# A change to a kernel

A Trainium2 kernel in raw Bass. Each change is traced through the code before it is run; then its result is given, and at the end why.

## The inputs

From the reference program:

~~~python
D_MODEL = 1024
BATCH = 1
SEQ = 512
DEPTH = 1
GRID_W = 64
CTX_LEN = 256
DN_HEADS = 4
DN_DK = 128
DN_DV = 128
DN_QK = DN_HEADS * DN_DK
DN_WIDTH = DN_HEADS * DN_DV
DN_CONV_DIM = 2 * DN_QK + DN_WIDTH
SHORT_CONV = 7
CHUNK = 64
CF_CH = 512
CF_K = 31
D_MIX = DN_WIDTH + CF_CH
OFF_Z = DN_CONV_DIM
OFF_BA = OFF_Z + DN_WIDTH
OFF_CF = OFF_BA + 4 * DN_HEADS
D_IN = OFF_CF + 2 * CF_CH
N_EXPERTS = 64
TOP_K = 6
N_GROUPS = 8
TOPK_GROUPS = 4
D_EXPERT = 256
D_SHARED = 256
ROUTED_SCALE = 2.5
MOE_BLOCK = 128
EPS = 1e-6
SSM_GROUP = 16
SSM_WIDTH = D_MODEL // 2
SSM_GROUPS = SSM_WIDTH // SSM_GROUP
SSM_STATE = 64
CONV_WIDTH = D_MODEL
CONV_K = 3
D_FF = 4 * D_MODEL
NORM_EPS = 1e-6
DT_MIN = 1e-3
DT_MAX = 1e-1
SPLIT_SIZES = (SSM_WIDTH, CONV_WIDTH, CONV_WIDTH, CONV_WIDTH, D_MODEL, D_MODEL)
IN_COLS = sum(SPLIT_SIZES)
SPLIT_POINTS = tuple(int(v) for v in np.cumsum(SPLIT_SIZES)[:-1])
_drawn_inputs = setup_inputs
def setup_inputs(seed=0):
    out = dict(first_inputs(seed))
    for name, value in second_inputs(seed + 1).items():
        if name != "x":
            out[name + "_2"] = value
    return out
def setup_inputs(seed=0):
    import zlib
    import numpy as np
    out = dict(_drawn_inputs(seed))
    spreads = {}
    factors = {'c_ctx': 3.91,
     'cf_ln_g': 2.912,
     'cf_ln_b': 3.62,
     'norm_mix_g_2': 3.038,
     'b_in_2': 3.031,
     'lam_re_2': 64.0,
     'lam_im_2': 38.272,
     'log_dt_2': 39.616,
     'ssm_b_re_2': 54.24,
     'ssm_b_im_2': 54.4,
     'ssm_c_re_2': 54.728,
     'ssm_c_im_2': 53.432,
     'conv_b_2': 24.565,
     'norm_mlp_g_2': 12.962,
     'norm_final_g_2': 8.083,
     'ssm_d_2': 8.0}
    for name, (base, spread) in spreads.items():
        noise = np.random.default_rng([zlib.crc32(name.encode()), seed]).standard_normal(out[name].shape)
        drawn = base * np.exp(spread * noise) if base else spread * noise
        out[name] = jnp.asarray(drawn.astype(out[name].dtype))
    for name, factor in factors.items():
        out[name] = (out[name] * factor).astype(out[name].dtype)
    return out
~~~

## The kernel

This version passes the check below. Parts that the changes do not touch are left out, as marked.

~~~python
import concourse.bass as bass
from concourse import mybir
from contextlib import ExitStack
F32 = mybir.dt.float32
U32 = mybir.dt.uint32
I32 = mybir.dt.int32
ALU = mybir.AluOpType
ACT = mybir.ActivationFunctionType
AX = mybir.AxisListType
P = 128
D = 1024
KD = D // P
T_X, T_C = 512, 256
NT_X, NT_C = T_X // P, T_C // P
# ... lines 15 to 18 left out
CONV_K = 7
PAD = CONV_K // 2
LC = T_C + PAD + T_X
CF_K = 31
CF_ROWS, CF_W = 8, 64
EPS = 1e-6
LEVELS = [2, 4, 8, 16, 32]
N_EXP, TOP_K, N_GRP, GRP, KEEP_GRP = 64, 6, 8, 8, 4
F_EXP = 256
# ... lines 28 to 30 left out
EXPW = KD * 2 * F_EXP + 2 * D
# ... lines 32 to 53 left out
def build(nc, a, out, h2d, yd):
    ctx = ExitStack()
    with ctx:
# ... lines 57 to 59 left out
        def S(name):
            if name not in sems:
                sems[name] = nc.alloc_semaphore(f"{PHASES[phase[0]]}_{name}")
            return sems[name]
        top = [0]
        def at(off, n):
            assert off + n <= 53184, (off, n)
            top[0] = max(top[0], off + n)
            return arena[:, off:off + n]
        bank = [ctx.enter_context(nc.psum_tensor(f"bank{i}", [P, 512], F32)) for i in range(8)]
# ... lines 70 to 85 left out
        modrow = at(o, 4 * D).rearrange("p (r d) -> p r d", r=4)
# ... lines 87 to 93 left out
        ident = at(o, P); o += P
        ones = at(o, P); o += P
        upto = at(o, 2 * P).rearrange("p (d c) -> p d c", d=2); o += 2 * P
        lvl = at(o, 2 * 6 * P).rearrange("p (d l c) -> p d l c", d=2, l=6); o += 12 * P
# ... lines 98 to 102 left out
        for off, n in free:
# ... lines 104 to 140 left out
        xr = at(o, NT_X * D).rearrange("p (t d) -> p t d", t=NT_X)
# ... lines 142 to 161 left out
        def bc(ap, shape):
            return ap.to_broadcast(shape)
# ... lines 164 to 174 left out
        with nc.Block() as block:
# ... lines 176 to 561 left out
            def _(dve):
                count = {}
                def link(ins, signal="dve_chain"):
                    count[signal] = count.get(signal, 0) + 1
                    ins.then_inc(S(signal), 1)
                    dve.wait_ge(S(signal), count[signal])
# ... lines 568 to 645 left out
                for t in range(NT):
# ... lines 647 to 658 left out
                    ins = dve.tensor_tensor(h4(kn[:, t, :]), h4(bank[1][:, :]), bc(r3[:, 0, :, :], [P, 4, P]), ALU.mult)
                    if t >= NT_C:
                        ins = dve.tensor_tensor(h4(qn[:, t - NT_C, :]), h4(bank[0][:, :]), bc(r3[:, 1, :, :], [P, 4, P]), ALU.mult)
# ... lines 662 to 665 left out
                for p in range(6):
                    both = [(l, d, t) for l, (d, t) in enumerate(PAIRS[p])]
                    for l, d, t in both:
# ... lines 669 to 683 left out
                        for c in range(2):
                            r = slice(CHUNK * c, CHUNK * c + CHUNK)
                            i = CHUNK * c + last
                            ins = dve.tensor_copy(kdl[l][r], h4(L["lt"])[r, :, i:i + 1])
# ... lines 688 to 758 left out
                for n in range(8):
                    half, t = n // 4, n % 4
# ... lines 761 to 765 left out
                    dve.tensor_tensor(xr[:, t, cs_], xr[:, t, cs_], gtmp[n % 2], ALU.add).then_inc(S("xmid"), 1)
            @block.gpsimd
            def _(pool):
# ... lines 769 to 771 left out
                pool.memset(lvl.rearrange("p d l c -> p (d l c)"), 1.0).then_inc(S("ident"), 1)
                pool.wait_ge(S("ident"), 1)
                pool.affine_select(out=ident, in_=ident, compare_op=ALU.not_equal, fill=1.0, base=0, pattern=[[-1, P]],
                                   channel_multiplier=1).then_inc(S("ident"), 1)
                nm = [0]
                def keep(ap, op, base, pattern, cm):
                    pool.affine_select(out=ap, in_=ap, compare_op=op, fill=0.0, base=base, pattern=pattern,
                                       channel_multiplier=cm).then_inc(S("mk"), 1)
                    nm[0] += 1
                    pool.wait_ge(S("mk"), nm[0])
                for d in range(2):
# ... lines 783 to 789 left out
                    for l, s in enumerate([1] + LEVELS):
                        m = lvl[:, d, l, :]
                        nb = P // (2 * s)
# ... lines 793 to 805 left out
                for p in range(6):
                    both = [(l, d, t) for l, (d, t) in enumerate(PAIRS[p])]
                    for l, d, t in both:
# ... lines 809 to 811 left out
                        pool.tensor_tensor(h4(L["ct"]), bc(upto[:, d:d + 1, :], [P, 4, P]),
                                           bc(gg[:, t, d, :].rearrange("p (h o) -> p h o", o=1), [P, 4, P]), ALU.mult).then_inc(S(f"ug{l}"), 1)
# ... lines 814 to 827 left out
                        pool.tensor_tensor(h4(L["kd"]), h4(kn[:, t, :]), bc(kdl[l], [P, 4, P]), ALU.mult).then_inc(S(f"kd{l}"), 1)
                    for n in range(5):
                        for l, d, t in both:
                            L = lane[l]
                            pool.wait_ge(S(f"lt{l}"), p + 1)
                            if n >= 1:
# ... lines 834 to 871 stand in the diff
        ra = [at(RT + 256 * i, 256) for i in range(20)]
        rsm = [at(RT + 5120 + 32 * i, 32) for i in range(32)]
        sqj = [at(tmpA + D * i, D) for i in range(2)]
        BIG = 1.0e30
        def w(eng, name, val):
            if val is None or isinstance(val, int) and val <= 0:
                return
# ... lines 879 to 885 stand in the diff
                body(i)
            return n
        def load_moe(sp):
            sp.dma_start(gffn, a["rows"][ROWS["g_ffn"][0]:ROWS["g_ffn"][0] + D].partition_broadcast(P)).then_inc(S("gffn_in"), 16)
            sp.dma_start(cols2, a["cols2"]).then_inc(S("cols2_in"), 16)
            sp.dma_start(w_sh, a["wsh"]).then_inc(S("wsh_in"), 16)
            sp.dma_start(rbias, a["rows"][16:16 + N_EXP].partition_broadcast(P)).then_inc(S("rb_in"), 16)
# ... lines 893 to 923 stand in the diff
                    pe.wait_ge(S("h2"), 4)
                if k >= 4:
                    pe.wait_ge(S("h2T"), k - 3)
                for t in range(NT_X):
                    mm = pe.transpose(bank[k % 4][:, t * P:(t + 1) * P], h2[:, t, k * P:(k + 1) * P], ident)
# ... lines 929 to 931 left out
            rw = col2("router_w", 0, KD * N_EXP).rearrange("p (k c) -> p k c", k=KD)
# ... lines 933 to 938 left out
            wg = w_sh[:, 0:GUW].rearrange("p (k c) -> p k c", k=KD)
# ... lines 940 to 943 left out
            pe.wait_ge(S("mask"), 1)
            pe.wait_ge(S("tri"), 1)
            pe.wait_ge(S("th"), 1)
            for t in range(NT_X):
                for t2 in range(t):
                    pe.matmul(bank[4][:, t * N_EXP:(t + 1) * N_EXP], ones, ra[8][:, t2 * N_EXP:(t2 + 1) * N_EXP],
                              start=(t2 == 0), stop=False)
# ... lines 951 to 968 stand in the diff
                if u >= 3:
                    pe.wait_ge(S("shx"), u - 2)
                for k in range(2):
# ... lines 972 to 1040 stand in the diff
                    act.wait_ge(S("hss"), t - 1)
                act.activation(sqj[t % 2], xr[:, t, :], ACT.Square, accum_out=hss[:, t:t + 1]).then_inc(S("hss"), 1)
            act.wait_ge(S("hss"), 4)
            act.activation(hrt, hss, ACT.Sqrt, scale=1.0 / D, bias=eps1).then_inc(S("hrt"), 1)
            for k in range(KD):
                act.wait_ge(S("h2T_mm"), k + 1)
                act.activation(h2T[:, k, :], bank[k % 4][:, :], ACT.Copy).then_inc(S("h2T"), 1)
            act.wait_ge(S("lg_mm"), 1)
            act.wait_ge(S("hrt"), 1)
            act.activation(ra[0], bank[4][:, 0:256], ACT.Tanh, scale=0.5).then_inc(S("th"), 1)
# ... lines 1051 to 1077 stand in the diff
                count[signal] = count.get(signal, 0) + 1
                ins.then_inc(S(signal), 1)
                dve.wait_ge(S(signal), count[signal])
            dve.wait_ge(S("gffn_in"), 16)
            link(dve.tensor_scalar(modrow[:, 2, :], modrow[:, 2, :], 1.0, None, ALU.add))
            link(dve.tensor_tensor(modrow[:, 2, :], modrow[:, 2, :], gffn, ALU.mult))
            dve.wait_ge(S("hrt"), 1)
            link(dve.reciprocal(hrs, hrt))
            for t in range(NT_X):
                link(dve.scalar_tensor_tensor(out=h2[:, t, :], in0=xr[:, t, :], scalar=hrs[:, t:t + 1], in1=modrow[:, 2, :],
                                              op0=ALU.mult, op1=ALU.mult))
                dve.tensor_tensor(h2[:, t, :], h2[:, t, :], modrow[:, 1, :], ALU.add).then_inc(S("h2"), 1)
# ... lines 1090 to 1097 stand in the diff
            dve.memset(seg64, 1.0)
            link(dve.memset(seg8, 1.0))
            dve.memset(seg64.rearrange("p (t e) -> p t e", t=4)[:, :, 0:1], 0.0)
            link(dve.memset(seg8.rearrange("p (t e) -> p t e", t=4)[:, :, 0:1], 0.0))
            def v4(ap):
                return ap.rearrange("p (t e) -> p t e", t=4)
            def choose(val, m8, k, seg, gt, eq, cnt, cum, n):
# ... lines 1105 to 1118 left out
            for g in range(32):
                ins = dve.max(m8[:, g, :], sel[:, 8 * g:8 * g + 8])
# ... lines 1121 to 1123 left out
            for t in range(4):
                ins = dve.max(rsm[2][:, 8 * t:8 * t + 8], gs[:, 8 * t:8 * t + 8])
# ... lines 1126 to 1131 left out
            for t in range(4):
                ins = dve.max(rsm[8][:, 8 * t:8 * t + 8], ra[5][:, 64 * t:64 * t + 64])
            link(ins)
            choose(ra[5], rsm[8], TOP_K, seg64, ra[8], ra[7], rsm[9][:, 0:4], ra[9], N_EXP)
            mask = ra[8]
            dve.engine_nop().then_inc(S("mask"), 1)
            link(dve.tensor_tensor(ra[10], sc, mask, ALU.mult))
            dve.tensor_reduce(rsm[10][:, 0:4], v4(ra[10]), AX.X, ALU.add)
# ... lines 1140 to 1191 stand in the diff
                dve.wait_ge(S("sdn_mm"), u + 1)
                if u >= 1:
                    dve.wait_ge(S("shx2"), u)
                dve.tensor_tensor(xg[0][:, 0:512], bank[5 + u % 3][:, :], modrow[:, 3, c_], ALU.mult).then_inc(S("shx"), 1)
# ... lines 1196 to 1258 stand in the diff
            pool.affine_select(out=tri, in_=tri, compare_op=ALU.is_ge, fill=0.0, base=0, pattern=[[1, P]],
# ... lines 1260 to 1289 stand in the diff
            def _(sp):
                load_moe(sp)
# ... lines 1292 to 1344 left out
        with nc.Block() as block:
            @block.sync
            def _(sp):
# ... lines 1348 to 1357 left out
                sp.dma_start(growf, a["rows"][r0:r0 + D].partition_broadcast(P)).then_inc(S("gf_in"), 16)
# ... lines 1359 to 1361 left out
                for n in range(1, len(CHUNKS2)):
# ... lines 1363 to 1366 left out
                    if kind == "t" and j == 0:
                        sp.wait_ge(S("xmid2"), NT_X)
                        r1 = ROWS["g_final2"][0]
                        sp.dma_start(growf, a["rows"][r1:r1 + D].partition_broadcast(P)).then_inc(S("gf2_in"), 16)
                for t in range(NT_X):
                    sp.wait_ge(S("final"), t + 1)
                    sp.dma_start(out[t * P:(t + 1) * P, :], xr[:, t, :]).then_inc(S("out"), 16)
# ... lines 1374 to 1562 left out
                def link(ins, signal="dve_link"):
                    count[signal] = count.get(signal, 0) + 1
                    ins.then_inc(S(signal), 1)
                    dve.wait_ge(S(signal), count[signal])
# ... lines 1567 to 1619 left out
                dve.tensor_tensor(c["ei"], c["mag"], c["sn"], ALU.mult)
# ... lines 1621 to 1719 left out
                def link(ins):
                    links[0] += 1
                    ins.then_inc(S("pool_link"), 1)
                    pool.wait_ge(S("pool_link"), links[0])
# ... lines 1724 to 1835 left out
    h2d = nc.dram_tensor("h2_rows", (T_X, D), F32, kind="Internal").ap()
    yd = nc.dram_tensor("expert_rows", (T_X * TOP_K, D), F32, kind="Internal").ap()
# ... lines 1838 to 1840 left out
~~~

## The check

Each version is built for the chip and then run in the instruction-level simulator with its race detector on. The run must end, and the outputs must be finite and agree with the reference within bounds. A version can fail by a data race, a semaphore race, a deadlock, NaN or inf, wrong values, a read of memory that it has not written, or a refusal by the build. The simulator fills memory that was never written with NaN and refuses most reads of bytes that still belong to an earlier tile. The race detector takes semaphore waits and drains, with what follows from them, as order. Queue order serves between TensorE's matmuls and transposes, except in the row-tile case below; on another engine it does not order a compute instruction's write after an earlier compute instruction's read, whatever the distance. It also counts as data races, when nothing orders them, two engines on one PSUM bank and 32-partition quadrant, reads included; two matmuls from different row tiles of one tiling mode into one bank and quadrant; and two Pool instructions in which different Q7 cores both read or both write the same 16 partitions, the cores being counted from each operand's start partition. A wait on an engine's compute instruction covers its earlier compute instructions. Most reads of SBUF or PSUM bytes last written under another tensor's name are refused, padding included.

## Change 1, to the kernel above

~~~diff
--- before.py
+++ after.py
@@ -834,38 +834,43 @@
                                 pool.wait_ge(S(f"t1_mm{l}"), 5 * p + n)
                             pool.tensor_tensor(h4(L["ct"]), h4(L["lt"]), bc(lvl[:, d, n + 1:n + 2, :], [P, 4, P]), ALU.mult).then_inc(S(f"ct{l}"), 1)
         end_phase()
-        NCOL = 96
-        ITEM_RING = 3
-        BASE_GROUPS = N_EXP // ITEM_RING + 1
+        GROUP = 3
+        G_MIN, G_MAX = 22, 47
+        NCOL = GROUP * (G_MAX + 1)
         GUW = KD * 2 * F_EXP
-        slot = [at(EXPW * i, EXPW) for i in range(ITEM_RING)]
+        HALF = P // 2
+        slot = [at(EXPW * i, EXPW) for i in range(GROUP)]
         w_sh = at(RING * WCH + KD * (T_C + T_X), EXPW)
-        xg = [at(24576 + D * i, D) for i in range(ITEM_RING)]
+        xg = [at(24576 + D * i, D) for i in range(2)]
+        PL = 24576 + 2 * D
         MB = TB + N_COLS2
-        xgT = [at(MB + D * i, D).rearrange("p (k c) -> p k c", k=KD) for i in range(ITEM_RING)]
+        xgT = [at(MB + D * i, D).rearrange("p (k c) -> p k c", k=KD) for i in range(2)]
         sgl = at(MB, 1024).rearrange("p (m c) -> p m c", m=2)
         hs = at(MB + 1024, 1024).rearrange("p (m c) -> p m c", m=2)
+        posx = at(MB + 2048, 4 * NCOL).rearrange("p (t n) -> p t n", t=NT_X)
+        ei = at(MB + 2048 + 4 * NCOL, NCOL).bitcast(I32)
         oh = at(MB + 3072, 512).rearrange("p (t c) -> p t c", t=NT_X)
         ag = at(MB + 3584, F_EXP)
         aa = at(MB + 3840, F_EXP)
         aT = at(MB + 4096, F_EXP).rearrange("p (m c) -> p m c", m=2)
-        yb = [at(24576 + 3108 + 4096 + D * i, D) for i in range(ITEM_RING)]
-        posx = at(MB + 4352, 4 * NCOL).rearrange("p (t n) -> p t n", t=NT_X)
+        item_i = at(MB + 4352, NCOL).bitcast(I32)
+        item_f = at(MB + 4496, NCOL)
+        pair_f = at(PL, NCOL)
+        yb = [at(31780 + D * i, D) for i in range(2)]
         iof = at(MB + 4736, P)
-        ei = at(MB + 4864, NCOL).bitcast(I32)
         io_i = at(MB + 4960, P).bitcast(I32)
         cnt_i = at(MB + 5088, 2).bitcast(I32)
-        idx = [at(MB + 5090 + 2 * i, 2).bitcast(U32) for i in range(ITEM_RING)]
-        wsl = [at(MB + 5096 + i, 1) for i in range(ITEM_RING)]
-        sidx = [at(MB + 5150 + i, 1).bitcast(U32) for i in range(ITEM_RING)]
-        ve = at(MB + 5100, 16).rearrange("p (t v) -> p t v", t=NT_X)
+        gidx = [at(MB + 5090 + i, 1).bitcast(U32) for i in range(2)]
+        staged = [at(MB + 5092 + 2 * i, 2) for i in range(2)]
+        sidx = [at(MB + 5096 + i, 1).bitcast(U32) for i in range(2)]
+        wsl = [at(MB + 5098 + i, 1) for i in range(2)]
+        ve = at(PL + 160, 20).rearrange("p (t v) -> p t v", t=NT_X)
         tokf = at(MB + 5116, 4)
         tok6 = at(MB + 5120, 4)
         jp = at(MB + 5124, 1)
-        jp1 = at(MB + 5125, 1)
         tk_i = at(MB + 5126, 4).bitcast(I32)
         hss, hrt, hrs = at(MB + 5130, 4), at(MB + 5134, 4), at(MB + 5138, 4)
-        vx = lvl.rearrange("p d l c -> p (d l c)").rearrange("p (t n v) -> p t n v", t=NT_X, v=4)
+        vx = at(44953, NT_X * NCOL * 2).rearrange("p (t n v) -> p t n v", t=NT_X, v=2)
         tri = upto[:, 0, :]
         rbias = upto[:, 1, 0:N_EXP]
         RT = tmpA
@@ -879,7 +884,7 @@
             eng.wait_ge(S(name), val)
         def groups(eng, body):
             w(eng, "plan", 1)
-            n = eng.value_load(cnt_i[0:1, 0:1], min_val=0, max_val=8) + BASE_GROUPS
+            n = eng.value_load(cnt_i[0:1, 0:1], min_val=0, max_val=G_MAX - G_MIN) + G_MIN
             body(0)
             body(1)
             with eng.Fori(2, n) as i:
@@ -893,31 +898,45 @@
             for t in range(NT_X):
                 sp.wait_ge(S("h2"), t + 1)
                 sp.dma_start(h2d[t * P:(t + 1) * P, :], h2[:, t, :]).then_inc(S("h2_out"), 16)
-            def item(i, s):
-                n = i * ITEM_RING + s
-                e = n if isinstance(n, int) else sp.value_load(ei[0:1, bass.ds(n, 1)], min_val=0, max_val=N_EXP - 1)
-                src = a["wexp"][e] if isinstance(n, int) else a["wexp"][bass.ds(e, 1), :, :].rearrange("o p c -> p (o c)")
-                w(sp, "gu_mm", n - 2)
+            def weights(i, s):
+                if isinstance(i, int) and i == 0 and s == 0:
+                    return a["wexp"][0]
+                n = i * GROUP + s
+                e = sp.value_load(ei[0:1, n:n + 1] if isinstance(n, int) else ei[0:1, bass.ds(n, 1)], min_val=0, max_val=N_EXP - 1)
+                return a["wexp"][bass.ds(e, 1), :, :].rearrange("o p c -> p (o c)")
+            def gate_up(i, s):
+                src = weights(i, s)
+                w(sp, "gu_mm", 2 * i - 1 if s == 0 else 2 * i)
                 sp.dma_start(slot[s][:, 0:GUW], src[:, 0:GUW]).then_inc(S(f"wg{s}"), 16)
-                w(sp, "dn_mm", n - 2)
+            def downs(i, s):
+                src = weights(i, s)
+                w(sp, "dn_mm", 2 * i - 1 if s == 0 else 2 * i)
                 sp.dma_start(slot[s][:, GUW:], src[:, GUW:]).then_inc(S(f"wd{s}"), 16)
             def body(i):
-                for s in range(ITEM_RING):
-                    item(i, s)
-            item(0, 0)
-            item(0, 1)
+                gate_up(i, 0)
+                downs(i - 1, 1)
+                downs(i - 1, 2)
+                gate_up(i, 1)
+                gate_up(i, 2)
+                downs(i, 0)
+            gate_up(0, 0)
+            downs(0, 0)
             sp.wait_ge(S("plan"), 1)
-            item(0, 2)
-            n = sp.value_load(cnt_i[0:1, 0:1], min_val=0, max_val=8) + BASE_GROUPS
-            with sp.Fori(1, n) as i:
+            gate_up(0, 1)
+            gate_up(0, 2)
+            body(1)
+            n = sp.value_load(cnt_i[0:1, 0:1], min_val=0, max_val=G_MAX - G_MIN) + G_MIN
+            with sp.Fori(2, n) as i:
                 body(i)
+            downs(n - 1, 1)
+            downs(n - 1, 2)
             for t in range(NT_X):
                 if t == 0:
                     sp.wait_ge(S("scattered"), 1)
                     sp.wait_ge(S("moe_pe"), 1)
-                if t >= ITEM_RING:
-                    sp.wait_ge(S("comb"), t - ITEM_RING + 1)
-                sp.dma_start(slot[t % ITEM_RING], yd[t * P * TOP_K:(t + 1) * P * TOP_K, :].rearrange("(p k) d -> p (k d)", k=TOP_K)).then_inc(S(f"yd_in{t % ITEM_RING}"), 16)
+                if t >= GROUP:
+                    sp.wait_ge(S("comb"), t - GROUP + 1)
+                sp.dma_start(slot[t % GROUP], yd[t * P * TOP_K:(t + 1) * P * TOP_K, :].rearrange("(p k) d -> p (k d)", k=TOP_K)).then_inc(S(f"yd_in{t % GROUP}"), 16)
         def moe_pe(pe):
             for k in range(KD):
                 if k == 0:
@@ -951,18 +970,19 @@
                 pe.matmul(bank[4][:, t * N_EXP:(t + 1) * N_EXP], tri, ra[8][:, t * N_EXP:(t + 1) * N_EXP],
                           start=(t == 0), stop=True)
             for t in range(NT_X):
-                mm = pe.matmul(bank[4][:, 256:256 + N_EXP], ones, ra[8][:, t * N_EXP:(t + 1) * N_EXP], start=(t == 0), stop=(t == 3))
+                pe.matmul(bank[4][:, 256:256 + N_EXP], ones, ra[8][:, t * N_EXP:(t + 1) * N_EXP], start=(t == 0), stop=(t == 3))
+            for t in range(NT_X):
+                mm = pe.matmul(bank[4][0:N_EXP, 320:321], ra[8][:, t * N_EXP:(t + 1) * N_EXP], ones[:, 0:1], start=(t == 0), stop=(t == 3))
             mm.then_inc(S("cum_mm"), 1)
             pe.wait_ge(S("hs"), 2)
-            pe.wait_ge(S("over"), 1)
-            pe.transpose(bank[0][0:N_EXP, 0:P], ra[12][:, 0:N_EXP], ident)
-            pe.matmul(bank[0][:, 128:256], ra[13][:, 0:P], ident, start=True, stop=True)
-            mm = pe.matmul(bank[0][:, 256:384], ra[13][:, P:2 * P], ident, start=True, stop=True)
-            mm.then_inc(S("tr_mm"), 1)
-            for c, arr in enumerate((posx[:, :, 0:N_EXP], vx[:, :, 0:N_EXP, 1], vx[:, :, 0:N_EXP, 2])):
+            for c, arr in enumerate((ra[7], ra[11], ra[10])):
+                if c == 0:
+                    pe.wait_ge(S("vals"), 1)
+                if c == 2:
+                    pe.wait_ge(S("weights"), 1)
                 for t in range(NT_X):
-                    mm = pe.transpose(bank[1 + c][0:N_EXP, t * P:(t + 1) * P], arr[:, t, :], ident)
-            mm.then_inc(S("tr_mm"), 1)
+                    mm = pe.transpose(bank[1 + c][0:N_EXP, t * P:(t + 1) * P], arr[:, t * N_EXP:(t + 1) * N_EXP], ident)
+                mm.then_inc(S("tr_mm"), 1)
             wd = w_sh[:, GUW:].rearrange("p (k c) -> p k c", k=2)
             for u in range(8):
                 t, half = u // 2, u % 2
@@ -972,69 +992,94 @@
                     mm = pe.matmul(bank[5 + u % 3][:, :], hs[:, k, t * P:(t + 1) * P], wd[:, k, half * 512:half * 512 + 512],
                                    start=(k == 0), stop=(k == 1))
                 mm.then_inc(S("sdn_mm"), 1)
-            pe.wait_ge(S("trc"), 4)
-            for c in range(3):
-                for t in range(NT_X):
-                    mm = pe.matmul(bank[4][:, (c * 4 + t) * 32:(c * 4 + t + 1) * 32], trT[c][0:N_EXP, t * P:(t + 1) * P],
-                                   selT[0:N_EXP, 0:32], start=True, stop=True)
-            mm.then_inc(S("sel_mm"), 1)
+            pe.wait_ge(S("selected"), 1)
+            pe.matmul(bank[4][:, 0:NCOL], ones[0:N_EXP, :], expT[0:N_EXP, :], start=True, stop=True)
+            pe.matmul(bank[4][:, NCOL:2 * NCOL], ones[0:N_EXP, :], offT[0:N_EXP, :], start=True, stop=True).then_inc(S("off_mm"), 1)
+            pe.wait_ge(S("trc"), 3)
+            for t in range(NT_X):
+                for c in range(3):
+                    mm = pe.matmul(bank[t][:, c * NCOL:(c + 1) * NCOL], trT[c][0:N_EXP, t * P:(t + 1) * P],
+                                   selT[0:N_EXP, 0:NCOL], start=True, stop=True)
+                mm.then_inc(S("sel_mm"), 1)
             pe.wait_ge(S("plan"), 1)
             pe.wait_ge(S("shx"), 8)
-            def index(n):
+            def index(n, h):
                 w(pe, "oh", n + 1)
                 w(pe, "idx", n)
+                v = 3 if h == 0 else 5
                 for t in range(NT_X):
-                    mm = pe.matmul(bank[0][:, 0:4], oh[:, t, :], ve[:, t, :], start=(t == 0), stop=(t == NT_X - 1))
+                    mm = pe.matmul(bank[0][:, 0:v], oh[:, t, :], ve[:, t, 0:v], start=(t == 0), stop=(t == NT_X - 1))
                 mm.then_inc(S("ix_mm"), 1)
-            def turn(n, s, i):
-                w(pe, f"gat{s}", 16 * (i + 1))
+            def turn(n, h, i):
+                w(pe, f"gat{h}", 16 * (i + 1))
                 w(pe, "xgT", 2 * n)
                 for k in range(KD):
-                    mm = pe.transpose(bank[1 + k // 4][:, (k % 4) * P:(k % 4 + 1) * P], xg[s][:, k * P:(k + 1) * P], ident)
+                    mm = pe.transpose(bank[1 + k // 4][:, (k % 4) * P:(k % 4 + 1) * P], xg[h][:, k * P:(k + 1) * P], ident)
                     if k % 4 == 3:
                         mm.then_inc(S("xt_mm"), 1)
-            def down(n, s, i):
+            def down(n, h, i):
                 w(pe, "aT", n + 1)
-                w(pe, f"wd{s}", 16 * (i + 1))
                 w(pe, "y", n)
                 w(pe, "yy", n)
-                wv = slot[s][:, GUW:].rearrange("p (k c) -> p k c", k=2)
-                for half in range(2):
-                    for k in range(2):
-                        mm = pe.matmul(bank[5 + half][:, :], aT[:, k, :], wv[:, k, half * 512:half * 512 + 512],
-                                       start=(k == 0), stop=(k == 1))
+                if h == 0:
+                    w(pe, "wd0", 16 * (i + 1))
+                    wv = slot[0][:, GUW:].rearrange("p (k c) -> p k c", k=2)
+                    for half in range(2):
+                        for k in range(2):
+                            mm = pe.matmul(bank[5 + half][:, :], aT[:, k, :], wv[:, k, half * 512:half * 512 + 512],
+                                           start=(k == 0), stop=(k == 1))
+                else:
+                    w(pe, "wd1", 16 * (i + 1))
+                    w(pe, "wd2", 16 * (i + 1))
+                    wa, wb = [slot[s][:, GUW:].rearrange("p (k c) -> p k c", k=2) for s in (1, 2)]
+                    for half in range(2):
+                        c_ = slice(half * 512, half * 512 + 512)
+                        for k in range(2):
+                            pe.matmul(bank[5 + half][0:HALF, :], aT[:, k, 0:HALF], wa[:, k, c_], start=(k == 0), stop=(k == 1))
+                            mm = pe.matmul(bank[5 + half][HALF:P, :], aT[:, k, HALF:P], wb[:, k, c_], start=(k == 0), stop=(k == 1))
                 mm.then_inc(S("dn_mm"), 1)
             def body(i):
-                for s in range(ITEM_RING):
-                    n = i * ITEM_RING + s
+                for h in range(2):
+                    n = i * 2 + h
                     w(pe, "xgT", 2 * n + 1)
-                    w(pe, f"wg{s}", 16 * (i + 1))
                     w(pe, "aa", n)
-                    wv = slot[s][:, 0:GUW].rearrange("p (k c) -> p k c", k=KD)
-                    for k in range(KD):
-                        if k == 4:
-                            w(pe, "xgT", 2 * (n + 1))
-                        mm = pe.matmul(bank[3][:, :], xgT[s][:, k, :], wv[:, k, :], start=(k == 0), stop=(k == KD - 1))
+                    if h == 0:
+                        w(pe, "wg0", 16 * (i + 1))
+                        wv = slot[0][:, 0:GUW].rearrange("p (k c) -> p k c", k=KD)
+                        for k in range(KD):
+                            if k == 4:
+                                w(pe, "xgT", 2 * (n + 1))
+                            mm = pe.matmul(bank[3][:, :], xgT[0][:, k, :], wv[:, k, :], start=(k == 0), stop=(k == KD - 1))
+                    else:
+                        w(pe, "wg1", 16 * (i + 1))
+                        w(pe, "wg2", 16 * (i + 1))
+                        wa, wb = [slot[s][:, 0:GUW].rearrange("p (k c) -> p k c", k=KD) for s in (1, 2)]
+                        for k in range(KD):
+                            if k == 4:
+                                w(pe, "xgT", 2 * (n + 1))
+                            pe.matmul(bank[3][0:HALF, :], xgT[1][:, k, 0:HALF], wa[:, k, :], start=(k == 0), stop=(k == KD - 1))
+                            mm = pe.matmul(bank[3][HALF:P, :], xgT[1][:, k, HALF:P], wb[:, k, :], start=(k == 0), stop=(k == KD - 1))
                     mm.then_inc(S("gu_mm"), 1)
                     if not (isinstance(n, int) and n == 0):
-                        down(n - 1, (s - 1) % ITEM_RING, i if s else i - 1)
-                    index(n + 2)
-                    turn(n + 1, (s + 1) % ITEM_RING, i if s < 2 else i + 1)
+                        down(n - 1, 1 - h, i if h else i - 1)
+                    index(n + 2, h)
+                    turn(n + 1, 1 - h, i if h == 0 else i + 1)
                     w(pe, "aa", n + 1)
                     w(pe, "aT", n)
                     for m in range(2):
                         mm = pe.transpose(bank[4][:, m * P:(m + 1) * P], aa[:, m * P:(m + 1) * P], ident)
                     mm.then_inc(S("at_mm"), 1)
-            index(0)
-            index(1)
+            index(0, 0)
+            index(1, 1)
             turn(0, 0, 0)
             n = groups(pe, body)
-            down(n * ITEM_RING - 1, ITEM_RING - 1, n - 1)
-            pe.wait_ge(S("y"), n * ITEM_RING)
-            pe.wait_ge(S("yy"), n * ITEM_RING)
+            down(n * 2 - 1, 1, n - 1)
+            pe.wait_ge(S("y"), n * 2)
+            pe.wait_ge(S("yy"), n * 2)
             pe.sem_inc(S("moe_pe"), 1)
         trT = [at(RT + 256 * 14 + 512 * i, 512) for i in range(3)]
         selT = ra[6]
+        expT, offT = ra[3][:, 0:NCOL], ra[9][:, 0:NCOL]
         def moe_act(act):
             for t in range(NT_X):
                 if t >= 2:
@@ -1051,27 +1096,30 @@
             for m in range(2):
                 act.wait_ge(S("sgu_mm"), 2 * m + 1)
                 act.activation(sgl[:, m, :], bank[m][:, :], ACT.Silu).then_inc(S("sgl"), 1)
-            def widen(n, s):
+            for c in range(3):
+                act.wait_ge(S("tr_mm"), c + 1)
+                act.activation(trT[c][0:N_EXP, :], bank[1 + c][0:N_EXP, :], ACT.Copy).then_inc(S("trc"), 1)
+            def widen(n, h):
                 for c in range(2):
                     w(act, "xt_mm", 2 * n + c + 1)
-                    act.activation(xgT[s][:, 4 * c:4 * c + 4, :], bank[1 + c][:, :].rearrange("p (k c) -> p k c", k=4), ACT.Copy).then_inc(S("xgT"), 1)
-            def out(n, s, i):
+                    act.activation(xgT[h][:, 4 * c:4 * c + 4, :], bank[1 + c][:, :].rearrange("p (k c) -> p k c", k=4), ACT.Copy).then_inc(S("xgT"), 1)
+            def out(n, h, i):
                 w(act, "dn_mm", n + 1)
-                w(act, f"ys{s}", 16 * i)
-                act.activation(yb[s][:, 0:512], bank[5][:, :], ACT.Copy, scale=wsl[s]).then_inc(S("y"), 1)
+                w(act, f"ys{h}", 16 * i)
+                act.activation(yb[h][:, 0:512], bank[5][:, :], ACT.Copy, scale=wsl[h]).then_inc(S("y"), 1)
             def body(i):
-                for s in range(ITEM_RING):
-                    n = i * ITEM_RING + s
+                for h in range(2):
+                    n = i * 2 + h
                     w(act, "gu_mm", n + 1)
                     act.activation(ag, bank[3][:, 0:F_EXP], ACT.Silu).then_inc(S("ag"), 1)
                     if not (isinstance(n, int) and n == 0):
-                        out(n - 1, (s - 1) % ITEM_RING, i if s else i - 1)
-                    widen(n + 1, (s + 1) % ITEM_RING)
+                        out(n - 1, 1 - h, i if h else i - 1)
+                    widen(n + 1, 1 - h)
             act.wait_ge(S("sdn_mm"), 8)
             act.wait_ge(S("hs"), 2)
             widen(0, 0)
             n = groups(act, body)
-            out(n * ITEM_RING - 1, ITEM_RING - 1, n - 1)
+            out(n * 2 - 1, 1, n - 1)
         def moe_dve(dve):
             count = {}
             def link(ins, signal="dve_route"):
@@ -1090,8 +1138,10 @@
             dve.wait_ge(S("iota"), 1)
             dve.tensor_copy(iof, io_i)
             dve.tensor_copy(tokf, tk_i)
+            dve.tensor_copy(item_f, item_i)
+            dve.memset(pair_f, 1.0)
             link(dve.tensor_copy(jp, tk_i[:, 0:1]))
-            dve.tensor_scalar(jp1, jp, 1.0, None, ALU.add)
+            dve.memset(pair_f.rearrange("p (i s) -> p i s", s=GROUP)[:, :, 0:1], 0.0)
             link(dve.tensor_scalar(tok6, tokf, float(TOP_K), -1.0 - 4096.0, ALU.mult, ALU.add))
             link(dve.tensor_scalar(tokf, tokf, -4096.0, None, ALU.add))
             seg64, seg8 = ra[1], rsm[0]
@@ -1140,52 +1190,77 @@
             link(dve.tensor_tensor_scan(ra[11], seg64, mask, 0.0, ALU.mult, ALU.add))
             link(dve.reciprocal(rsm[11][:, 0:4], rsm[10][:, 0:4]))
             link(dve.tensor_scalar(rsm[11][:, 0:4], rsm[11][:, 0:4], ROUTED_SCALE, None, ALU.mult))
-            dve.memset(vx.rearrange("p t n v -> p (t n v)"), 0.0).then_inc(S("vx0"), 1)
-            dve.wait_ge(S("vx0"), 1)
             c3 = lambda ap: ap.rearrange("p (t o) -> p t o", o=1)
-            dve.tensor_tensor(vx[:, :, 0:N_EXP, 2], v4(ra[10]), bc(c3(rsm[11][:, 0:4]), [P, 4, N_EXP]), ALU.mult)
-            dve.tensor_tensor(vx[:, :, 0:N_EXP, 1], v4(ra[11]), bc(c3(tok6), [P, 4, N_EXP]), ALU.add)
-            link(dve.tensor_tensor(vx[:, :, :, 0], vx[:, :, :, 0], bc(c3(tokf), [P, 4, NCOL]), ALU.add))
+            dve.tensor_copy(ve[:, :, 0:1], c3(tokf))
+            dve.tensor_tensor(v4(ra[10]), v4(ra[10]), bc(c3(rsm[11][:, 0:4]), [P, 4, N_EXP]), ALU.mult)
+            dve.tensor_tensor(v4(ra[11]), v4(ra[11]), bc(c3(tok6), [P, 4, N_EXP]), ALU.add).then_inc(S("weights"), 1)
             for m in range(2):
                 dve.wait_ge(S("sgl"), m + 1)
                 dve.wait_ge(S("sgu_mm"), 2 * m + 2)
                 dve.tensor_tensor(hs[:, m, :], sgl[:, m, :], bank[2 + m][:, :], ALU.mult).then_inc(S("hs"), 1)
             dve.wait_ge(S("cum_mm"), 1)
-            link(dve.tensor_tensor(posx[:, :, 0:N_EXP], v4(bank[4][:, 0:256]), v4(mask), ALU.mult))
-            dve.tensor_scalar(posx[:, :, 0:N_EXP], posx[:, :, 0:N_EXP], -1.0, None, ALU.add)
-            tot, nb, incl, excl, M = ra[12][:, 64:128], ra[12][:, 128:192], ra[9][:, 0:64], ra[9][:, 64:128], ra[12][:, 0:64]
+            link(dve.tensor_tensor(v4(ra[7]), v4(bank[4][:, 0:256]), v4(mask), ALU.mult), "vals")
+            tot, ov, incl, excl = ra[12][:, 64:128], ra[12][:, 128:192], ra[13][:, 0:64], ra[13][:, 64:128]
+            key, tmp, less, one64 = ra[13][:, 128:192], ra[13][:, 192:256], ra[12][:, 0:64], ra[12][:, 192:256]
+            cnt, keyc, rank, ovc, exc, inc_, grp, itm = [rsm[12][:, q:q + 1] for q in range(8)]
+            lanes = slice(0, N_EXP)
+            dve.memset(cnt, 0.0)
+            dve.memset(one64, 1.0)
+            dve.tensor_scalar(less, iof[:, 0:N_EXP], jp, None, ALU.is_lt)
             link(dve.tensor_copy(tot, bank[4][:, 256:256 + N_EXP]))
-            link(dve.tensor_scalar(nb, tot, 128.5, None, ALU.is_gt))
-            link(dve.scalar_tensor_tensor(out=nb, in0=tot, scalar=256.5, in1=nb, op0=ALU.is_gt, op1=ALU.add))
-            link(dve.scalar_tensor_tensor(out=nb, in0=tot, scalar=384.5, in1=nb, op0=ALU.is_gt, op1=ALU.add))
-            link(dve.memset(ra[9][:, 128:192], 1.0))
-            link(dve.tensor_tensor_scan(incl, ra[9][:, 128:192], nb, 0.0, ALU.mult, ALU.add))
-            link(dve.tensor_tensor(excl, incl, nb, ALU.subtract))
-            link(dve.tensor_scalar(nb, excl, jp, None, ALU.is_le))
-            link(dve.scalar_tensor_tensor(out=M, in0=incl, scalar=jp, in1=nb, op0=ALU.is_gt, op1=ALU.mult))
-            dve.tensor_reduce(rsm[12][:, 0:1], M, AX.X, ALU.add)
-            dve.tensor_tensor(tot, M, iof[:, 0:N_EXP], ALU.mult)
-            link(dve.tensor_scalar(nb, excl, -1.0, jp1, ALU.mult, ALU.add))
-            link(dve.tensor_tensor(nb, nb, M, ALU.mult))
-            dve.tensor_reduce(rsm[12][:, 1:2], tot, AX.X, ALU.add)
-            link(dve.tensor_reduce(rsm[12][:, 2:3], nb, AX.X, ALU.add))
-            link(dve.tensor_scalar(rsm[12][:, 0:1], rsm[12][:, 0:1], -9.0, 9.0, ALU.mult, ALU.add))
-            link(dve.tensor_tensor(rsm[12][:, 2:3], rsm[12][:, 2:3], rsm[12][:, 0:1], ALU.add))
-            link(dve.tensor_scalar(rsm[12][:, 2:3], rsm[12][:, 2:3], -128.0, None, ALU.mult))
-            dve.tensor_copy(ra[13][:, 0:P], bc(rsm[12][:, 1:2], [P, P]))
-            link(dve.tensor_copy(ra[13][:, P:2 * P], bc(rsm[12][:, 2:3], [P, P])), "over")
-            link(dve.tensor_scalar(rsm[13][:, 0:8], iof[:, 0:8], 3.0, 2.0, ALU.mult, ALU.add))
+            dve.tensor_copy(cnt[lanes], bank[4][lanes, 320:321])
+            dve.tensor_scalar(ov, tot, 128.5, None, ALU.is_gt)
+            link(dve.scalar_tensor_tensor(out=key, in0=tot, scalar=64.0, in1=iof[:, 0:N_EXP], op0=ALU.mult, op1=ALU.subtract))
+            link(dve.tensor_scalar(keyc, cnt, 64.0, jp, ALU.mult, ALU.subtract))
+            dve.tensor_scalar(ovc, cnt, 128.5, None, ALU.is_gt)
+            link(dve.scalar_tensor_tensor(out=ov, in0=tot, scalar=256.5, in1=ov, op0=ALU.is_gt, op1=ALU.add))
+            dve.memset(key[:, 0:1], BIG)
+            link(dve.scalar_tensor_tensor(out=ovc, in0=cnt, scalar=256.5, in1=ovc, op0=ALU.is_gt, op1=ALU.add))
+            dve.memset(keyc[0:1], BIG)
+            link(dve.scalar_tensor_tensor(out=ov, in0=tot, scalar=384.5, in1=ov, op0=ALU.is_gt, op1=ALU.add))
+            link(dve.scalar_tensor_tensor(out=ovc, in0=cnt, scalar=384.5, in1=ovc, op0=ALU.is_gt, op1=ALU.add))
+            dve.tensor_scalar(tmp, key, keyc, None, ALU.is_gt)
+            link(dve.tensor_tensor_scan(incl, one64, ov, 0.0, ALU.mult, ALU.add))
+            dve.tensor_reduce(rank, tmp, AX.X, ALU.add)
+            link(dve.tensor_tensor(excl, ov, less, ALU.mult))
+            link(dve.tensor_reduce(exc, excl, AX.X, ALU.add))
+            dve.tensor_tensor(inc_, exc, ovc, ALU.add)
+            link(dve.tensor_scalar(tmp, tot, 64.5, None, ALU.is_gt))
+            link(dve.memset(tmp[:, 0:1], 1.0))
+            link(dve.tensor_reduce(grp, tmp, AX.X, ALU.add))
+            link(dve.tensor_tensor(grp, grp, incl[:, 63:64], ALU.add))
+            link(dve.tensor_scalar(rsm[13][:, 0:8], iof[:, 0:8], 3.0, 2.5, ALU.mult, ALU.add))
             link(dve.tensor_scalar(rsm[13][:, 0:8], rsm[13][:, 0:8], incl[:, 63:64], None, ALU.is_lt))
             link(dve.tensor_reduce(rsm[13][:, 8:9], rsm[13][:, 0:8], AX.X, ALU.add))
-            dve.tensor_copy(cnt_i[:, 0:1], rsm[13][:, 8:9])
-            dve.tensor_copy(ei[:, 0:N_EXP], io_i[:, 0:N_EXP])
-            dve.wait_ge(S("tr_mm"), 1)
-            dve.tensor_copy(ei[:, N_EXP:NCOL], bank[0][:, 128:160])
-            dve.tensor_copy(rsm[14], bank[0][:, 256:288])
-            link(dve.tensor_copy(selT[0:N_EXP, 0:P], bank[0][0:N_EXP, 0:P]), "trc")
-            dve.wait_ge(S("tr_mm"), 2)
-            for c in range(3):
-                dve.tensor_copy(trT[c][0:N_EXP, :], bank[1 + c][0:N_EXP, :]).then_inc(S("trc"), 1)
+            link(dve.tensor_scalar(grp, grp, float(-G_MIN), None, ALU.add))
+            link(dve.tensor_tensor(grp, grp, rsm[13][:, 8:9], ALU.max))
+            dve.tensor_copy(cnt_i[:, 0:1], grp)
+            link(dve.tensor_scalar(grp, grp, float(G_MIN), None, ALU.add))
+            col_item = ra[5][:, 0:NCOL]
+            link(dve.scalar_tensor_tensor(out=col_item, in0=pair_f, scalar=grp, in1=item_f, op0=ALU.mult, op1=ALU.add))
+            link(dve.tensor_scalar(itm, rank, 0.5, incl[:, 63:64], ALU.is_gt, ALU.mult))
+            link(dve.tensor_tensor(itm, itm, rank, ALU.add))
+            link(dve.tensor_scalar(selT[:, 0:NCOL], col_item, itm, None, ALU.is_equal))
+            part = ra[4][:, 0:NCOL]
+            link(dve.tensor_scalar(col_item, col_item, -1.0, None, ALU.add))
+            dve.tensor_scalar(offT, col_item, exc, 1.0, ALU.subtract, ALU.add)
+            link(dve.tensor_scalar(part, col_item, exc, None, ALU.is_ge))
+            link(dve.scalar_tensor_tensor(out=part, in0=col_item, scalar=inc_, in1=part, op0=ALU.is_lt, op1=ALU.mult))
+            dve.scalar_tensor_tensor(out=offT, in0=offT, scalar=128.0, in1=part, op0=ALU.mult, op1=ALU.mult)
+            link(dve.tensor_tensor(selT[:, 0:NCOL], selT[:, 0:NCOL], part, ALU.add))
+            link(dve.tensor_scalar(expT, selT[:, 0:NCOL], jp, None, ALU.mult), "selected")
+            off = ra[0][:, 0:NCOL]
+            dve.wait_ge(S("off_mm"), 1)
+            dve.tensor_copy(ei, bank[4][:, 0:NCOL])
+            link(dve.tensor_scalar(off, bank[4][:, NCOL:2 * NCOL], 1.0, None, ALU.add))
+            for h in range(2):
+                ins = dve.memset(xg[h], 0.0)
+            ins.then_inc(S("xg0"), 1)
+            for t in range(NT_X):
+                dve.wait_ge(S("sel_mm"), t + 1)
+                dve.tensor_tensor(posx[:, t, :], bank[t][:, 0:NCOL], off, ALU.subtract)
+                ins = dve.tensor_copy(vx[:, t, :, :], bank[t][:, NCOL:3 * NCOL].rearrange("p (v n) -> p n v", v=2))
+            ins.then_inc(S("plan"), 1)
             for u in range(8):
                 t, half = u // 2, u % 2
                 c_ = slice(half * 512, half * 512 + 512)
@@ -1196,63 +1271,74 @@
                 dve.wait_ge(S("shx"), u + 1)
                 dve.tensor_tensor(xr[:, t, c_], xr[:, t, c_], xg[0][:, 0:512], ALU.add).then_inc(S("shx2"), 1)
             dve.wait_ge(S("shx2"), 8)
-            for s in range(ITEM_RING):
-                ins = dve.memset(xg[s], 0.0)
-            ins.then_inc(S("xg0"), 1)
-            dve.wait_ge(S("sel_mm"), 1)
-            sv = bank[4][:, 0:384].rearrange("p (c t n) -> p c t n", c=3, t=4)
-            dve.tensor_tensor(posx[:, :, N_EXP:NCOL], sv[:, 0], bc(rsm[14].rearrange("p (o n) -> p o n", o=1), [P, 4, 32]), ALU.add)
-            dve.tensor_copy(vx[:, :, N_EXP:NCOL, 1], sv[:, 1])
-            dve.tensor_copy(vx[:, :, N_EXP:NCOL, 2], sv[:, 2]).then_inc(S("plan"), 1)
             dve.wait_ge(S("plan"), 1)
-            def onehot(n):
+            def onehot(n, i, h):
                 w(dve, "ix_mm", n)
-                sl = slice(n, n + 1) if isinstance(n, int) else bass.ds(n, 1)
-                dve.tensor_copy(ve, vx[:, :, sl, :].rearrange("p t o v -> p t (o v)"))
-                dve.tensor_tensor(oh, bc(iof.rearrange("p (o c) -> p o c", o=1), [P, 4, P]), bc(posx[:, :, sl], [P, 4, P]),
-                                  ALU.is_equal).then_inc(S("oh"), 1)
-            def index(n, s, behind):
+                c = i * GROUP
+                if h == 0:
+                    at_ = slice(c, c + 1) if isinstance(c, int) else bass.ds(c, 1)
+                    dve.tensor_copy(ve[:, :, 1:3], vx[:, :, at_, :].rearrange("p t o v -> p t (o v)"))
+                    dve.tensor_tensor(oh, bc(iof.rearrange("p (o c) -> p o c", o=1), [P, 4, P]), bc(posx[:, :, at_], [P, 4, P]),
+                                      ALU.is_equal).then_inc(S("oh"), 1)
+                else:
+                    at_ = slice(c + 1, c + 3) if isinstance(c, int) else bass.ds(c + 1, 2)
+                    dve.tensor_copy(ve[:, :, 1:5], vx[:, :, at_, :].rearrange("p t o v -> p t (o v)"))
+                    dve.tensor_tensor(oh.rearrange("p t (b c) -> p t b c", b=2),
+                                      bc(iof[:, 0:HALF].rearrange("p (o b c) -> p o b c", o=1, b=1), [P, 4, 2, HALF]),
+                                      bc(posx[:, :, at_].rearrange("p t (b o) -> p t b o", o=1), [P, 4, 2, HALF]),
+                                      ALU.is_equal).then_inc(S("oh"), 1)
+            def index(n, h):
                 w(dve, "ix_mm", n + 1)
-                w(dve, "y", behind)
-                w(dve, "yy", behind)
-                dve.tensor_scalar(idx[s], bank[0][:, 0:2], 4096.0, None, ALU.add)
-                dve.tensor_copy(wsl[s], bank[0][:, 2:3]).then_inc(S("idx"), 1)
-            def out(n, s, i):
+                dve.tensor_scalar(gidx[h], bank[0][:, 0:1], 4096.0, None, ALU.add)
+                if h == 0:
+                    dve.tensor_copy(staged[h], bank[0][:, 1:3]).then_inc(S("idx"), 1)
+                else:
+                    dve.tensor_copy(staged[h][0:HALF], bank[0][0:HALF, 1:3])
+                    dve.tensor_copy(staged[h][HALF:P], bank[0][HALF:P, 3:5]).then_inc(S("idx"), 1)
+            def settle(n, h, i):
+                w(dve, f"ys{h}", 16 * i)
+                w(dve, "idx", n + 1)
+                dve.tensor_scalar(sidx[h], staged[h][:, 0:1], 4096.0, None, ALU.add)
+                dve.tensor_copy(wsl[h], staged[h][:, 1:2]).then_inc(S("settled"), 1)
+            def out(n, h, i):
                 w(dve, "dn_mm", n + 1)
-                w(dve, f"ys{s}", 16 * i)
-                dve.tensor_copy(sidx[s], idx[s][:, 1:2])
-                dve.tensor_scalar(yb[s][:, 512:1024], bank[6][:, :], wsl[s], None, ALU.mult).then_inc(S("yy"), 1)
+                w(dve, "settled", n + 1)
+                dve.tensor_scalar(yb[h][:, 512:1024], bank[6][:, :], wsl[h], None, ALU.mult).then_inc(S("yy"), 1)
             def body(i):
-                for s in range(ITEM_RING):
-                    n = i * ITEM_RING + s
-                    onehot(n + 2)
+                for h in range(2):
+                    n = i * 2 + h
+                    onehot(n + 2, i + 1, h)
                     w(dve, "ag", n + 1)
                     w(dve, "at_mm", n)
                     dve.tensor_tensor(aa, ag, bank[3][:, F_EXP:2 * F_EXP], ALU.mult).then_inc(S("aa"), 1)
                     if not (isinstance(n, int) and n == 0):
-                        out(n - 1, (s - 1) % ITEM_RING, i if s else i - 1)
-                    index(n + 2, (s + 2) % ITEM_RING, n)
+                        out(n - 1, 1 - h, i if h else i - 1)
+                    settle(n, h, i)
+                    index(n + 2, h)
                     w(dve, "at_mm", n + 1)
                     w(dve, "dn_mm", n)
                     dve.tensor_copy(aT, bank[4][:, 0:F_EXP].rearrange("p (m c) -> p m c", m=2)).then_inc(S("aT"), 1)
-            onehot(0)
-            index(0, 0, 0)
-            onehot(1)
-            index(1, 1, 0)
+            onehot(0, 0, 0)
+            index(0, 0)
+            onehot(1, 0, 1)
+            index(1, 1)
             n = groups(dve, body)
-            out(n * ITEM_RING - 1, ITEM_RING - 1, n - 1)
+            out(n * 2 - 1, 1, n - 1)
             for t in range(NT_X):
-                dve.wait_ge(S(f"yd_in{t % ITEM_RING}"), 16 * (t // ITEM_RING + 1))
+                dve.wait_ge(S(f"yd_in{t % GROUP}"), 16 * (t // GROUP + 1))
                 if t >= 1:
                     dve.wait_ge(S("combined"), 2 * t)
                 red = xgT[0].rearrange("p k c -> p (k c)")
-                dve.tensor_reduce(red, slot[t % ITEM_RING].rearrange("p (k d) -> p d k", k=TOP_K), AX.X, ALU.add).then_inc(S("comb"), 1)
+                dve.tensor_reduce(red, slot[t % GROUP].rearrange("p (k d) -> p d k", k=TOP_K), AX.X, ALU.add).then_inc(S("comb"), 1)
                 dve.wait_ge(S("comb"), t + 1)
                 dve.tensor_tensor(red, red, modrow[:, 3, :], ALU.mult).then_inc(S("combined"), 1)
                 dve.wait_ge(S("combined"), 2 * t + 1)
                 dve.tensor_tensor(xr[:, t, :], xr[:, t, :], red, ALU.add).then_inc(S("combined"), 1)
         def moe_pool(pool):
             pool.iota(io_i, pattern=[[1, P]], base=0, channel_multiplier=0)
+            each = item_i.rearrange("p (i s) -> p i s", s=GROUP)
+            pool.iota(each[:, :, 0:1], pattern=[[1, G_MAX + 1], [0, 1]], base=0, channel_multiplier=0)
+            pool.iota(each[:, :, 1:3], pattern=[[2, G_MAX + 1], [1, 2]], base=0, channel_multiplier=0)
             pool.iota(tk_i, pattern=[[P, 4]], base=0, channel_multiplier=1).then_inc(S("iota"), 1)
             pool.memset(tri, 1.0).then_inc(S("tri0"), 1)
             pool.wait_ge(S("tri0"), 1)
@@ -1260,30 +1346,30 @@
                                channel_multiplier=-1).then_inc(S("tri"), 1)
             pool.wait_ge(S("h2_out"), 16 * NT_X)
             pool.wait_ge(S("xg0"), 1)
-            def gather(n, s):
+            def gather(n, h):
                 w(pool, "idx", n + 1)
-                w(pool, "xt_mm", 2 * (n - 2))
+                w(pool, "xt_mm", 2 * (n - 1))
                 pool.sem_inc(S("tick"), 1)
-                pool.indirect_dma_start(xg[s], None, h2d, bass.IndirectOffsetOnAxis(ap=idx[s][:, 0:1], axis=0),
-                                        bounds_check=T_X - 1, oob_is_err=False).then_inc(S(f"gat{s}"), 16)
-            def scatter(n, s):
+                pool.indirect_dma_start(xg[h], None, h2d, bass.IndirectOffsetOnAxis(ap=gidx[h], axis=0),
+                                        bounds_check=T_X - 1, oob_is_err=False).then_inc(S(f"gat{h}"), 16)
+            def scatter(n, h):
                 w(pool, "y", n + 1)
                 w(pool, "yy", n + 1)
                 pool.sem_inc(S("tick"), 1)
-                pool.indirect_dma_start(yd, bass.IndirectOffsetOnAxis(ap=sidx[s], axis=0), yb[s], None,
-                                        bounds_check=T_X * TOP_K - 1, oob_is_err=False).then_inc(S(f"ys{s}"), 16)
+                pool.indirect_dma_start(yd, bass.IndirectOffsetOnAxis(ap=sidx[h], axis=0), yb[h], None,
+                                        bounds_check=T_X * TOP_K - 1, oob_is_err=False).then_inc(S(f"ys{h}"), 16)
             def body(i):
-                for s in range(ITEM_RING):
-                    n = i * ITEM_RING + s
+                for h in range(2):
+                    n = i * 2 + h
                     if not (isinstance(n, int) and n == 0):
-                        scatter(n - 1, (s - 1) % ITEM_RING)
-                    gather(n + 2, (s + 2) % ITEM_RING)
+                        scatter(n - 1, 1 - h)
+                    gather(n + 2, h)
             gather(0, 0)
             gather(1, 1)
             n = groups(pool, body)
-            scatter(n * ITEM_RING - 1, ITEM_RING - 1)
-            for s in range(ITEM_RING):
-                pool.wait_ge(S(f"ys{s}"), 16 * n)
+            scatter(n * 2 - 1, 1)
+            for h in range(2):
+                pool.wait_ge(S(f"ys{h}"), 16 * n)
             pool.sem_inc(S("scattered"), 1)
         with nc.Block() as block:
             @block.sync
~~~

### Trace

1. Hunks in order.
 - Layout: NCOL 96 becomes 144, two-deep `xg`, `xgT`, `yb`, and new `pair_f`, `item_i`, `item_f`, `staged`, `gidx`; `posx`, `ei`, `ve`, `vx` move.
 - `groups`: 22 to 47 groups of three weight slots and two tile items.
 - SP: `gate_up`/`downs` split, semaphores `wg*`, `wd*`, `gu_mm`, `dn_mm`.
 - PE planning: bank 4 column 320, transposes into banks 1 to 3, selection into banks 0 to 3.
 - PE body: second item split into partition halves 0:64 and 64:128.
 - ACT: copies `trT`, raises `trc`.
 - DVE: iota copies, ranking chain on `rsm[12]`, `ra[12]`, `ra[13]`, then `expT`, `offT`, `posx`, `vx`, earlier `xg` memset, `settle`.
 - Pool: two iotas, two-deep gather/scatter.

2. Space. `posx` is MB+2048..2624, `ei` ends at MB+2768, `oh` starts at MB+3072. `item_i` is MB+4352..4496, `item_f` ends at 4640, `iof` starts at 4736. `gidx` 5090..5091, `staged` 5092..5095, `sidx` 5096..5097, `wsl` 5098..5099: no overlap. `pair_f` is 26624..26768 and `ve` 26784..26804, after `xg[1]`, which ends at 26624. `vx` runs 44953..46105; what lives there, and what lives early at 26624, stands in left-out lines.

3. PE planning. The column 320 group has M=64, N=1 and starts after the 256:320 group closed. Its first matmul clears only the written bits of bank 4, not the data, and no other group is open there, so the totals survive. Transposes c=0 and c=1 wait on `vals`, which comes after the `ra[11]` write on DVE; c=2 waits on `weights`. Banks 1 to 3 were last read before `hs` reached 2. ACT copies bank 1+c after `tr_mm` c+1, and the selection matmuls wait `trc` 3. Columns reach 3*144 = 432, below 512. This closes.

4. Split matmuls. Is `bank[3][0:HALF]` against `bank[3][HALF:P]` a conflict? Both use K=128, hence the same row tile, and write different quadrants. The Trainium skill's PSUM page states that zero regions are per bank and written quadrants, so each group's `start` leaves the other's bits alone. Closed.

5. SP and PE loop. Group 0: SP issues gate 0 and down 0, waits `plan`, then gates 1 and 2. In `body(1)`, `gate_up(1,0)` waits `gu_mm` 1, `downs(0,1)` waits nothing, `gate_up(1,1)` waits `gu_mm` 2, `downs(1,0)` waits `dn_mm` 1. PE item 1 needs `wg1`, `wg2` at 16, both already issued; `down(0)` needs `wd0` 16; `down(1)` in group 1 needs `wd1`, `wd2`, issued before `gate_up(1,1)`. A middle trip i=5 waits `gu_mm` 9 and 10 in the same way, and the tail issues the last two downs. No cycle appears.

6. The DVE ranking chain, instruction by instruction. `cnt` is cleared, a linked copy follows, then `cnt[lanes]` is written: ordered. `key` and `keyc` are each linked before the BIG memsets, and later links cover those memsets before `tmp` reads them. `ovc` is unlinked at first, but `link(... out=ov ...)` follows before its next use. `rank` is covered by the link on `excl`, `exc` is linked before `inc_`, and `tmp` is rewritten only after two more links.

7. Next in that chain: `link(dve.tensor_tensor(grp, grp, rsm[13][:, 8:9], ALU.max))`, then `dve.tensor_copy(cnt_i[:, 0:1], grp)`, then `link(dve.tensor_scalar(grp, grp, float(G_MIN), None, ALU.add))`. Is the copy's read of `grp` ordered before the in-place write? The copy is bare, with neither increment nor wait. `link` puts its wait after the instruction that it wraps, so nothing stands between the read and the write. The check says that on an engine other than TensorE queue order does not order a write after an earlier read. The two overlap on the same `rsm[12]` column. By that rule nothing orders the two. In value it would also matter: `cnt_i` must get the count less 22, while `grp` then becomes the full count.

8. Later planning. `offT` is written unlinked, but two links on `part` precede its rewrite. `off`, `posx` and `vx` follow `off_mm` and `sel_mm`. The `xg` memset now precedes the shared-output loop, which writes `xg[0][:, 0:512]`. Between them are waits on `sel_mm` and `sdn_mm` only, and those follow from `selected`, raised before the memset. So that write after write has only queue order too; the check names write-after-read explicitly and does not spell out this form. Leftover values in `xg[0]` rows are finite and harmless, since unmatched rows get index 4096 in both the gather and the scatter and are skipped.

9. The loop. `settle(n, h, i)` reads `staged[h]` with no self-wait after it, and `index(n + 2, h)` then writes `staged[h]`. Does `w(dve, "ix_mm", n + 3)` order it? PE's `index(n+2)` waits `oh` n+3 and `idx` n+2, both issued before `settle(n)`. With n=0: `oh` 3 came from `onehot(2)` at the top of the body and `idx` 2 from the prologue. The wait on `settled` 1 stands in the later `out(0)`. So this is a second write after an unordered read.

10. Remaining loop buffers. `wsl[h]` for item n is written before `aT` n+1, which PE's `down(n)` awaits, so ACT reads it after it is written. Its reuse waits `ys{h}` 16*i, which covers the previous scatter and the `y`/`yy` that the scatter waited for. `gidx[h]` is rewritten after `ix_mm` n+3, which PE reaches after consuming the gather of n. These close.

11. Weighing. The arithmetic and the semaphore counts hold together as far as printed. The first unordered pair found is the write to `grp` after the bare `tensor_copy` that reads it, met once in planning; the `staged` reuse comes later in each group, and the `xg[0]` overwrite is a companion. Nothing printed before it points to a build refusal. The forecast is a data race on DVE.

Verdict before the run: it fails with a data race (chance of passing: 10 in 100).

### Result

The version deadlocked.

~~~text
DeadlockException: Deadlock detected!
simulate(): machine quiescent with 52 timeline(s) still parked — deadlock:
  core 0 I-5032: parked on SemWait { wait: SyncWait { sync_type: semaphore, id: 108, ant_name: Some("experts_plan"), wait_mode: sem_ge_imm, wait_value: Some(1), wait_reg: None }, receive_overhead_ns: 0 }
  core 0 I-5517: parked on SemWait { wait: SyncWait { sync_type: semaphore, id: 134, ant_name: Some("experts_shx"), wait_mode: sem_ge_imm, wait_value: Some(1), wait_reg: None }, receive_overhead_ns: 29 }
  core 0 I-5950: parked on SemWait { wait: SyncWait { sync_type: semaphore, id: 133, ant_name: Some("experts_sdn_mm"), wait_mode: sem_ge_imm, wait_value: Some(8), wait_reg: None }, receive_overhead_ns: 4 }
[cut]
~~~

## Trying a fix

The printed part of the message shows waits on `experts_plan` 1, `experts_shx` 1 (I-5517) and `experts_sdn_mm` 8 (I-5950); the rest is cut. `shx` 1 is PE's wait at u=3 of its shared-output loop; `sdn_mm` 8 is ACT's. DVE now raises `shx` only after its waits on `off_mm` and `sel_mm`. PE issues those matmuls after all eight u. The change set this off by moving DVE's selection work ahead of its shared loop. A repair must give both engines one order; moving PE's loop keeps `plan` early, whereas moving DVE's would delay it. Steps 7, 8 and 9 name orderings for the copy of `grp`, the `xg` memset and the reuse of `staged`; this stop can hide the last two. Each gets a wait.

~~~diff
--- before.py
+++ after.py
@@ -984,4 +984,13 @@
                     mm = pe.transpose(bank[1 + c][0:N_EXP, t * P:(t + 1) * P], arr[:, t * N_EXP:(t + 1) * N_EXP], ident)
                 mm.then_inc(S("tr_mm"), 1)
+            pe.wait_ge(S("selected"), 1)
+            pe.matmul(bank[4][:, 0:NCOL], ones[0:N_EXP, :], expT[0:N_EXP, :], start=True, stop=True)
+            pe.matmul(bank[4][:, NCOL:2 * NCOL], ones[0:N_EXP, :], offT[0:N_EXP, :], start=True, stop=True).then_inc(S("off_mm"), 1)
+            pe.wait_ge(S("trc"), 3)
+            for t in range(NT_X):
+                for c in range(3):
+                    mm = pe.matmul(bank[t][:, c * NCOL:(c + 1) * NCOL], trT[c][0:N_EXP, t * P:(t + 1) * P],
+                                   selT[0:N_EXP, 0:NCOL], start=True, stop=True)
+                mm.then_inc(S("sel_mm"), 1)
             wd = w_sh[:, GUW:].rearrange("p (k c) -> p k c", k=2)
             for u in range(8):
@@ -993,13 +1002,4 @@
                                    start=(k == 0), stop=(k == 1))
                 mm.then_inc(S("sdn_mm"), 1)
-            pe.wait_ge(S("selected"), 1)
-            pe.matmul(bank[4][:, 0:NCOL], ones[0:N_EXP, :], expT[0:N_EXP, :], start=True, stop=True)
-            pe.matmul(bank[4][:, NCOL:2 * NCOL], ones[0:N_EXP, :], offT[0:N_EXP, :], start=True, stop=True).then_inc(S("off_mm"), 1)
-            pe.wait_ge(S("trc"), 3)
-            for t in range(NT_X):
-                for c in range(3):
-                    mm = pe.matmul(bank[t][:, c * NCOL:(c + 1) * NCOL], trT[c][0:N_EXP, t * P:(t + 1) * P],
-                                   selT[0:N_EXP, 0:NCOL], start=True, stop=True)
-                mm.then_inc(S("sel_mm"), 1)
             pe.wait_ge(S("plan"), 1)
             pe.wait_ge(S("shx"), 8)
@@ -1235,5 +1235,5 @@
             link(dve.tensor_scalar(grp, grp, float(-G_MIN), None, ALU.add))
             link(dve.tensor_tensor(grp, grp, rsm[13][:, 8:9], ALU.max))
-            dve.tensor_copy(cnt_i[:, 0:1], grp)
+            link(dve.tensor_copy(cnt_i[:, 0:1], grp))
             link(dve.tensor_scalar(grp, grp, float(G_MIN), None, ALU.add))
             col_item = ra[5][:, 0:NCOL]
@@ -1257,4 +1257,5 @@
                 ins = dve.memset(xg[h], 0.0)
             ins.then_inc(S("xg0"), 1)
+            dve.wait_ge(S("xg0"), 1)
             for t in range(NT_X):
                 dve.wait_ge(S("sel_mm"), t + 1)
@@ -1290,4 +1291,5 @@
             def index(n, h):
                 w(dve, "ix_mm", n + 1)
+                w(dve, "settled", n - 1)
                 dve.tensor_scalar(gidx[h], bank[0][:, 0:1], 4096.0, None, ALU.add)
                 if h == 0:
~~~

PE reaches `off_mm` and `sel_mm` without any `shx`; DVE raises `plan` and then meets PE in the shared loop, whose counts stay unchanged. Item n-2 has been settled before `index(n)`, so the count n-1 is reachable, and the two other waits follow their own increments. Banks 5 to 7 stay apart from banks 0 to 4. The main risk is a space overlap with a left-out buffer or a wrong planning value that the deadlock hid. Chance of passing: 66 in 100.

The patched version passed the check.

The run confirms the cure of the deadlock (not run on a chip). "A repair must give both engines one order" is too strong: `if u >= 3` lets the first three turns stay before the selection. The patch gives up their overlap with DVE's ranking. It keeps the early `plan`. The waits for `grp`, `xg` and `staged` were tested only together with the move, so none is proven necessary.

## Why change 1 failed

The rule is the code's own waits: a wait can pass only if the engine that raises its count can get there without what the waiter has yet to issue. `bank[5 + u % 3]` gives PE three turns before it needs DVE to free a bank.

Before the change DVE finished the shared loop before its `sel_mm` wait, in the same order as PE, and had no `off_mm` wait. That shared order protected both loops.

A chip would hang as well: the Trainium skill's page on debugging hangs lists an unsatisfiable set of semaphore waits as a cause (not run).

The trace in hindsight. No step set PE's planning sequence beside DVE's. Step 3 closed the planning matmuls by banks and `tr_mm`/`trc`, and step 5 tested only the expert loop before writing "No cycle appears". The PE loop over `shx`, printed in full across the listing and the diff, was never run by hand.

Step 8 touched the place and misread it. It said that the `sdn_mm` waits "follow from `selected`", but in the failing version PE issues that loop before `pe.wait_ge(S("selected"), 1)`. Step 11 then wrote that the semaphore counts "hold together as far as printed", which is false for the printed `shx` and `off_mm` waits, and its forecast of a data race missed the deadlock.

By the check's rule nothing orders step 7's pair on `grp`, and both instructions stand before DVE's wait on `off_mm`, but the printed message of the failing run names only the deadlock. The patched version links the copy, so its pass says nothing for or against that pair left unlinked.

Step 9's `staged` reuse comes after `plan` and was never reached in the failing run. The patched version adds `w(dve, "settled", n - 1)`, and for step 8's overwrite of `xg[0]` a wait on `xg0`. No run tested either place without its wait.

To carry over. When a change moves an engine's block below new waits, run the other engines' unchanged loops up to their first wait on that block's semaphore, and check that the signal needed for the new waits is issued before it. Here a three-bank ring let only three turns through.
